# A change to a kernel

A Trainium2 kernel in raw Bass. Each change is traced through the code before it is run; then its result is given, and at the end why.

## The inputs

From the reference program:

~~~python
D_MODEL = 1024
BATCH = 1
SEQ = 1024
DEPTH = 1
CHUNK = 64
GDN_DK = 128
GDN_DV = 128
GDN_HEADS = D_MODEL // GDN_DV
GDN_QK_W = GDN_HEADS * GDN_DK
GDN_V_W = GDN_HEADS * GDN_DV
GDN_CONV = 4
GDN_CONV_W = 2 * GDN_QK_W + GDN_V_W
L2_EPS = 1e-6
RMS_EPS = 1e-6
SWA_HEAD_DIM = 64
SWA_Q_HEADS = D_MODEL // SWA_HEAD_DIM
SWA_KV_HEADS = 2
SWA_GROUP = SWA_Q_HEADS // SWA_KV_HEADS
SWA_Q_W = SWA_Q_HEADS * SWA_HEAD_DIM
SWA_KV_W = SWA_KV_HEADS * SWA_HEAD_DIM
WINDOW = 128
WIN_CHUNKS = WINDOW // CHUNK
N_BUCKETS = 32
MAX_DISTANCE = 128
PROJ_SIZES = (GDN_CONV_W, GDN_V_W, GDN_HEADS, GDN_HEADS, SWA_Q_W, SWA_KV_W, SWA_KV_W, D_MODEL, D_MODEL)
PROJ_WIDTH = sum(PROJ_SIZES)
N_GROUPS = 4
EXPERTS_PER_GROUP = 8
N_EXPERTS = N_GROUPS * EXPERTS_PER_GROUP
TOP_K = 2
EXPERT_FF = D_MODEL // 2
EXPERT_BLOCK = 256
LN_EPS = 1e-5
DEEPNORM_ALPHA = (2 * DEPTH) ** 0.25
DEEPNORM_BETA = (8 * DEPTH) ** -0.25
kernel_name = 'hybrid_gdn_swa_sink_hmoe_deepnorm_block'
~~~

The reference program's inputs, by name, type and shape:

~~~text
x: float32 [1, 1024, 1024]
c: float32 [1, 1024]
ln_in_g: float32 [1024]
ln_in_b: float32 [1024]
rel_bias: float32 [32, 16]
w_ada: float32 [1, 1024, 6144]
b_ada: float32 [1, 6144]
w_in: float32 [1, 1024, 7440]
conv_w: float32 [1, 4, 3072]
a_log: float32 [1, 8]
dt_bias: float32 [1, 8]
gdn_norm_w: float32 [1, 128]
sinks: float32 [1, 16]
w_out: float32 [1, 1024, 1024]
ln1_g: float32 [1, 1024]
ln1_b: float32 [1, 1024]
w_group: float32 [1, 1024, 4]
b_group: float32 [1, 4]
w_router: float32 [1, 1024, 32]
b_router: float32 [1, 32]
w_gate: float32 [1, 32, 1024, 512]
w_up: float32 [1, 32, 1024, 512]
w_down: float32 [1, 32, 512, 1024]
ln2_g: float32 [1, 1024]
ln2_b: float32 [1, 1024]
~~~

## The kernel

This version passes the check below. Parts that the changes do not touch are left out, as marked.

~~~python
from contextlib import ExitStack
import numpy as np
import concourse.bass as bass
from concourse import mybir
F32 = mybir.dt.float32
F16 = mybir.dt.float16
U32 = mybir.dt.uint32
I32 = mybir.dt.int32
ALU = mybir.AluOpType
ACT = mybir.ActivationFunctionType
X = mybir.AxisListType.X
P = 128
# ... lines 13 to 16 left out
CHUNK = 64
H = 8
# ... lines 19 to 22 left out
LEVELS = 6
# ... lines 24 to 38 left out
for _name, _w in (("ident", P), ("ones", P), ("cum", P), ("chunk_ones", P), ("half", 2 * P), ("ident_chunk", CHUNK), ("mask_t", CHUNK),
                  ("mask_s", CHUNK), ("level", LEVELS * CHUNK), ("before", P), ("iota", P), ("token", 2 * TC),
# ... lines 41 to 57 left out
def constants():
# ... lines 59 to 70 left out
    put("ident_chunk", (ic == jc) * 1.0)
    put("mask_t", np.where(jc >= ic, 0.0, -BIG))
    put("mask_s", np.where(ic > jc, 0.0, -BIG))
    put("level", np.concatenate([((ic >> (k + 1) == jc >> (k + 1)) & ((ic >> k) % 2 == 1) & ((jc >> k) % 2 == 0)) * 1.0
                                 for k in range(LEVELS)], 1))
# ... lines 76 to 101 left out
class Memory:
# ... lines 103 to 113 left out
    def const(self, name, rows=P):
        a, w = CONST[name]
        return self.table[0:rows, a:a + w]
# ... lines 117 to 156 left out
        last = pe.matmul(m.ps[:, 2 * j + half, :], m.gate16[n % 2][:, j, wp, k, :], m.u[:, up, k, half * 512:half * 512 + 512],
                         start=(t == 0), stop=(t == 3 * KC - 1))
    if end == 6 * KC:
        last.then_inc(m.gate_mm, 1)
def prepare(nc, m, a):
# ... lines 162 to 164 left out
    with ExitStack() as ctx:
# ... lines 166 to 192 left out
        ps = m.ps
# ... lines 194 to 216 left out
        def _(pe):
            pe.wait_ge(table_in, 16)
            pe.wait_ge(vecs_in, 32)
            pe.transpose(ps[:, 0, 0:VEC_N], vec_rows[:], m.const("ident")[0:VEC_N, 0:VEC_N])
            pe.transpose(ps[:, 0, VEC_N:VEC_N + 96], conv_rows[:], m.const("ident")[0:96, 0:96]).then_inc(vecs_t, 1)
# ... lines 222 to 228 left out
            def columns(n):
                pe.wait_ge(row_ok[n], 1)
                for j in range(4 * n, 4 * n + 4):
                    last = pe.transpose(ps[:, 6, j:j + 1], ada_row[0:1, j * P:(j + 1) * P], m.const("ident")[0:1, 0:1])
                last.then_inc(cols_mm, 1)
            def turn(n):
# ... lines 235 to 237 left out
                for c in range(4):
                    last = pe.transpose(ps[:, 2 + n % 4, c * P:(c + 1) * P], x[:, 4 * half + c, k * P:(k + 1) * P], m.const("ident"))
# ... lines 240 to 258 left out
            for j in range(KC):
                last = pe.matmul(ps[:, 6, KC + j:KC + j + 1], part[:, j * P:(j + 1) * P], m.const("ones")[:, 0:1], start=True, stop=True)
# ... lines 261 to 264 left out
            for n in range(4, 2 * KC):
                turn(n)
                keys(n - 4)
                if n == 8:
                    pe.wait_ge(rel_in, 16)
                    pe.wait_ge(rest_in, 16)
                    pe.matmul(ps[0:QH, 7, 0:320], rel[:], m.const("one_hot", BUCKETS), start=True, stop=True).then_inc(bias_mm, 1)
# ... lines 272 to 359 left out
def attention(nc, m, a):
# ... lines 361 to 366 left out
    with ExitStack() as ctx:
# ... lines 368 to 384 left out
        ps, sinks = m.ps, m.small[:, 16:32]
# ... lines 386 to 398 left out
        def _(pe):
# ... lines 400 to 440 left out
            def turn(t):
# ... lines 442 to 444 left out
                for h in range(4):
                    for s in range(2):
                        at = (h % 2) * 2 * P + s * P
                        last = pe.transpose(ps[:, 4 + h // 2, at:at + P], pr[:, t % 2, h, s * P:(s + 1) * P], m.const("ident"))
# ... lines 449 to 532 left out
        def _(dve):
# ... lines 534 to 582 left out
            step(nc.vector.tensor_tensor(bias[:], bias[:], m.const("window").rearrange("p (o j) -> p o j", o=1).to_broadcast([P, QH, KEYS]), ALU.add))
# ... lines 584 to 593 left out
def project(nc, m, a):
# ... lines 595 to 600 left out
    with ExitStack() as ctx:
# ... lines 602 to 610 left out
        rows = m.o[:, 6:8, :]
# ... lines 612 to 634 left out
        ps = m.ps
# ... lines 636 to 642 left out
        def _(sp):
# ... lines 644 to 663 left out
            sp.dma_start(rows[:, 0, :], a["ln_in_g"].rearrange("(o d) -> o d", o=1).to_broadcast([P, D])).then_inc(rows_in, 16)
            sp.dma_start(rows[:, 1, :], a["ln_in_b"].rearrange("(o d) -> o d", o=1).to_broadcast([P, D])).then_inc(rows_in, 16)
# ... lines 666 to 702 left out
        def _(pe):
# ... lines 704 to 714 left out
            def extras(p):
                if p in KEYED:
# ... lines 717 to 719 left out
                    for b in range(2):
                        for half in range(2):
                            last = pe.matmul(ps[0:1, 4 + 2 * b + half, :], m.const("ones")[:, 0:1], sq[:, b, half * 512:half * 512 + 512],
                                             start=True, stop=True)
                    last.then_inc(ssq_mm, 1)
                for n in ADA_AT.get(p, ()):
# ... lines 726 to 734 left out
                    pe.matmul(ps[0:1, ada_bank(n), :], m.const("ones")[:, 0:1], part[:, n % 2, :], start=True, stop=True).then_inc(ada_mm, 1)
                if p == 8:
                    pe.wait_ge(g_ok, 1)
                    for n, lhs in enumerate((m.const("cum"), m.const("chunk_ones"), m.const("half")[:, 0:P], m.const("half")[:, P:])):
                        last = pe.matmul(ps[:, 7, n * 64:(n + 1) * 64], lhs, tab[:, :, G, :], start=True, stop=True)
                    last.then_inc(sums_mm, 1)
                if p == 9:
                    pe.wait_ge(ada_ok, 6)
                    pe.wait_ge(tab_ok, 1)
                    pe.transpose(ps[0:TC * H, 5, 0:P], sc[:, 3].rearrange("p c h -> p (c h)"), m.const("ident")).then_inc(gc_t, 1)
                    pe.wait_ge(ssq_in, 16)
                    pe.transpose(ps[:, 6, 0:TC * H], ssq_rows[:], m.const("ident")[0:TC * H, 0:TC * H]).then_inc(ssq_t, 1)
# ... lines 747 to 816 left out
        def _(dve):
# ... lines 818 to 896 left out
            def residual(c):
                if c == 0:
                    dve.wait_ge(rows_in, 32)
                    step(nc.vector.tensor_scalar(rows[:], rows[:], ALPHA, None, ALU.mult))
                    step.settle()
                for h in range(2):
                    dve.wait_ge(z_in[h], 16 * (c + 1))
                    step(nc.vector.tensor_scalar(z[:, h, :], z[:, h, :], m.ln_mv[:, c, 0:1], m.ln_rstd[:, c:c + 1], ALU.subtract, ALU.mult))
                    step.settle()
                    step(nc.vector.tensor_tensor(z[:, h, :], z[:, h, :], rows[:, 0, h * 512:h * 512 + 512], ALU.mult))
                    step.settle()
                    nc.vector.tensor_tensor(z[:, h, :], z[:, h, :], rows[:, 1, h * 512:h * 512 + 512], ALU.add).then_inc(z_ok, 1)
            for p in range(PAIRS):
                if 1 <= p < PAIRS - 1:
                    split_low(p + 1)
                if p in PARTIAL_AT:
                    partial(PARTIAL_AT[p])
                if 2 <= p < 2 + TC:
                    residual(p - 2)
                if p < PAIRS - 1:
                    convolve(p)
                if p == 3:
                    partial(3)
                for n in ADA_AT.get(p - 1, ()):
                    row(n)
                if p == 10:
                    key_scalars()
                if p == 5:
                    nc.vector.memset(eps[:], NORM_EPS).then_inc(eps_ok, 1)
                    softplus_arguments()
                if p == 7:
                    log_decays()
                if p == 9:
                    decay_sums()
        @block.gpsimd
        def _(pool):
            for p in range(POOLED):
                if 2 <= p < 2 + TC:
                    for h in range(2):
                        pool.wait_ge(z_ok, 2 * (p - 2) + h + 1)
                        pool.dma_start(res_view[:, p - 2, h * 512:h * 512 + 512], z[:, h, :]).then_inc(z_out[h], 16)
                if p - 1 in KEYED:
                    for b in range(2):
                        n = (p - 1 - KEYED[0]) * 2 + b
                        pool.wait_ge(ssq_ok, n + 1)
                        pool.dma_start(m.ssq_dram[n:n + 1, :], ssq[:]).then_inc(ssq_out[b], 16)
                if p == 9:
                    for b in range(2):
                        pool.wait_ge(ssq_out[b], 64)
                    pool.dma_start(ssq_rows[:], m.ssq_dram.rearrange("h (c p) -> (h c) p", p=P)).then_inc(ssq_in, 16)
                for b in range(2):
                    n = p * 2 + b
                    pool.wait_ge(silu_ok, n + 1)
                    pool.dma_start(m.qkv_dram[n], silu[:, p % 2, b, :]).then_inc(stored[p % 2][b], 16)
                for n in ADA_AT.get(p - 1, ()):
                    pool.wait_ge(ada_ok, n + 1)
                    pool.dma_start(ada_flat[:, 2 * D + n * 512:2 * D + (n + 1) * 512], row_piece(n)).then_inc(ada_out[n % 2], 16)
            for b in range(2):
                pool.wait_ge(ssq_out[b], 16 * 4)
                pool.wait_ge(z_out[b], 16 * TC)
                pool.wait_ge(ada_out[b], 16 * 3)
def delta_rule(nc, m, a):
    with ExitStack() as ctx:
        tiles = m.tiles
        gb = m.gb
        eg = m.yb[:, 0:2, :].rearrange("p s (h t) -> p s h t", h=H)
        wide = lambda name: m.sb(name, [P, H, P], ctx=ctx)
        chunked = lambda name: m.sb(name, [P, H, CHUNK], ctx=ctx)
        xs, ds_, dt_, ln = chunked("decay_steps"), chunked("decay_s"), chunked("decay_t"), chunked("minus_lower")
        cm, at = m.sb("level_parts", [P, 2, H, CHUNK], ctx=ctx), m.sb("attention_t", [P, 2, H, CHUNK], ctx=ctx)
        t_, tt, nsb, ttb, ttw = chunked("inverse"), chunked("inverse_t"), chunked("level_product"), chunked("inverse_t_beta"), chunked("inverse_t_gc")
        vt, kt, kd, u, vn = wide("v_rows"), wide("k_rows"), wide("k_decayed"), wide("u_rows"), wide("v_new")
        s_, sg, orow = wide("state"), wide("state_decayed"), wide("output_rows")
        wq = m.sb("w_and_q", [P, 2, H, P], ctx=ctx)
        tab, egl = m.tab, m.egl
        G, GC, NBETA, EKD, BG, BETA = range(6)
        sems = {n: m.sem("delta_" + n) for n in (
            "x_ok ds_ok dt_ok scaled_ok kk_mm qk_mm "
            "ln_ok cm_ok t0_ok tt_mm tt0_ok n_mm n_ok x_mm tt_ok t_ok at_ok tok_mm v_ok k_ok kd_ok ttb_ok ttw_ok u_mm u_ok w_mm w_ok "
            "qg_ok sg_ok v_mm vn_ok dstate_mm s_ok o_mm o_row_ok o_t o_ok dve").split()}
        S = lambda name: sems[name]
        qkv_in = m.tile_in
        gb_in, eg_in = m.gb_in, [m.sem(f"delta_eg_in{side}") for side in range(2)]
        LAST_PAIR = 11
        raw, acc = m.raw, m.o[:, 0:2, :]
        last_silu = m.o[:, 4:6, :]
        conv = m.vecs[:, VEC_N:].rearrange("p (t n) -> p t n", t=4)
# ... lines 984 to 989 stand in the diff
        heads = lambda g: slice(4 * g, 4 * g + 4)
        at8 = lambda h: slice(h * CHUNK, (h + 1) * CHUNK)
        at4 = lambda h, half=0: slice(half * 256 + (h % 4) * CHUNK, half * 256 + (h % 4 + 1) * CHUNK)
        wide4 = lambda h: slice((h % 4) * P, (h % 4 + 1) * P)
        qkv = m.qkv_dram.rearrange("n p t -> p n t")
        gc_view = m.gc_dram.rearrange("(c h) x t -> c h x t", c=TC)
        col = lambda c, j, hs=slice(0, H): tab[:, c, j, hs].rearrange("p (h o) -> p h o", o=1)
        scalars = lambda c, j, n: col(c, j).to_broadcast([P, H, n])
        over = lambda name, k=0: m.const(name)[:, k * CHUNK:(k + 1) * CHUNK].rearrange("p (o t) -> p o t", o=1).to_broadcast([P, H, CHUNK])
        LAST = TC - 1
        block = ctx.enter_context(nc.Block())
        @block.sync
        def _(sp):
            def load_queries_keys(c):
                if c >= 2:
                    sp.wait_ge(S("tok_mm"), 2 * (c - 1))
                    sp.wait_ge(S("qg_ok"), c - 1)
                sp.dma_start(tiles[:, c % 2, 0:2 * H], qkv[:, 0:2 * H, c * P:(c + 1) * P]).then_inc(qkv_in[c % 2], 16)
            def load_values(c):
                sp.dma_start(tiles[:, c % 2, 2 * H:], qkv[:, 2 * H:, c * P:(c + 1) * P]).then_inc(v_in[c % 2], 16)
            def load_decays(c):
                if c >= 2:
                    sp.wait_ge(S("x_ok"), c - 1)
                    sp.wait_ge(S("qg_ok"), c - 1)
                if c >= 1:
                    for s in range(2):
                        sp.dma_start(gb[rows[s], c % 2], gc_view[c:c + 1, :, 0, rows[s]].to_broadcast([CHUNK, H, CHUNK])).then_inc(gb_in[c % 2], 16)
                sp.dma_start(eg[:, c % 2], gc_view[c:c + 1, :, 1, :].to_broadcast([P, H, P])).then_inc(eg_in[c % 2], 16)
            load_decays(0)
            load_decays(1)
            for b in range(2):
                sp.wait_ge(m.silu_ok, 2 * LAST_PAIR + b + 1)
                sp.dma_start(m.qkv_dram[2 * LAST_PAIR + b], last_silu[:, b, :]).then_inc(m.late_out, 16)
            sp.wait_ge(m.late_out, 16 * 6)
            load_values(0)
            load_values(1)
            for c in range(2, TC):
                load_decays(c)
                load_queries_keys(c)
                load_values(c)
                if c == 2:
                    load_gates(m, a, sp, 0)
        @block.tensor
        def _(pe):
            def similarities(c):
                side = c % 2
                pe.wait_ge(qkv_in[side], (c // 2 + 1) * 16)
                if c >= 1:
                    pe.wait_ge(S("tt_ok"), c * 10)
                    pe.wait_ge(S("t_ok"), c * 8)
                for b, first, signal in ((2, 8, "kk_mm"), (3, 0, "qk_mm")):
                    for h in range(H):
                        for r in rows:
                            last = pe.matmul(ps[r, b, at8(h)], tiles[:, side, 8 + h, r], tiles[:, side, first + h, r], start=True, stop=True)
                    last.then_inc(S(signal), 1)
            def solutions(c):
                pe.wait_ge(S("ttb_ok"), c + 1)
                pe.wait_ge(S("v_ok"), c + 1)
                for h in range(H):
                    for r in rows:
                        last = pe.matmul(ps[r, 4 + h // 4, wide4(h)], ttb[r, h, :], vt[r, h, :], start=True, stop=True)
                last.then_inc(S("u_mm"), 1)
                pe.wait_ge(S("ttw_ok"), c + 1)
                pe.wait_ge(S("k_ok"), c + 1)
                pe.wait_ge(S("kd_ok"), c + 1)
                for h in range(H):
                    for s, r in enumerate(rows):
                        last = pe.matmul(ps[:, 6 + s, at8(h)], kt[r, h, :], ttw[r, h, :], start=True, stop=True)
                last.then_inc(S("w_mm"), 1)
# ... lines 1059 to 1069 stand in the diff
                for g in range(2):
                    if k == 1:
                        pe.wait_ge(S("tt0_ok"), c * 2 + g + 1)
# ... lines 1073 to 1080 stand in the diff
                    pe.wait_ge(S("at_ok"), c + 1)
                for g in range(2):
                    pe.wait_ge(S("n_ok"), c * 10 + 2 * (k - 1) + g + 1)
# ... lines 1084 to 1095 stand in the diff
                if c >= 1:
                    pe.wait_ge(S("s_ok"), c * 2 + 1)
                for h in range(H):
                    last = pe.transpose(ps[:, 4 + h // 4, wide4(h)], tiles[:, c % 2, 16 + h, :], m.const("ident"))
                last.then_inc(S("tok_mm"), 1)
            def key_rows(c):
                if c >= 1:
                    pe.wait_ge(S("o_ok"), c)
                for h in range(H):
                    last = pe.transpose(ps[:, 6 + h // 4, wide4(h)], tiles[:, c % 2, 8 + h, :], m.const("ident"))
                last.then_inc(S("tok_mm"), 1)
            def turn_output(c):
                pe.wait_ge(S("o_row_ok"), c * 2 + 2)
                for h in range(H):
                    last = pe.transpose(ps[:, 6 + h // 4, wide4(h)], orow[:, h, :], m.const("ident"))
                last.then_inc(S("o_t"), 1)
            def read_state(c, s):
                if s == 0:
                    pe.wait_ge(S("u_ok"), c + 1)
                    pe.wait_ge(S("w_ok"), c + 1)
                    pe.wait_ge(S("qg_ok"), c + 1)
                pe.wait_ge(S("s_ok"), c * 2 + s + 1)
                for h in range(H):
                    last = pe.matmul(ps[:, 4 + 2 * s + h // 4, wide4(h)], wq[:, s, h, :], s_[:, h, :], start=(h % 4 == 0), stop=False,
                                     skip_group_check=True)
                    if h % 4 == 3:
                        last.then_inc(S("v_mm"), 1)
            def write_state(c, s):
                r = rows[s]
                pe.wait_ge(S("vn_ok"), c * 2 + s + 1)
                if not (c == LAST and s == 1):
                    if s == 1:
                        pe.wait_ge(S("o_row_ok"), c * 2 + 1)
                    for h in range(H):
                        last = pe.matmul(ps[:, 6 - 2 * s + h // 4, wide4(h)], kd[r, h, :], vn[r, h, :], start=True, stop=True)
                    last.then_inc(S("dstate_mm"), 1)
                for h in range(H):
                    last = pe.matmul(ps[rows[1 - s], 4 + 2 * s + h // 4, wide4(h)], at[r, c % 2, h, :], vn[r, h, :], start=False, stop=True,
                                     skip_group_check=True)
                last.then_inc(S("o_mm"), 1)
            for c in range(TC):
                similarities(c)
                if c >= 1:
                    solutions(c - 1)
                turn(c)
                if c >= 1:
                    read_state(c - 1, 0)
                level(c, 1)
                if c >= 1:
                    write_state(c - 1, 0)
                level(c, 2)
                if c >= 1:
                    read_state(c - 1, 1)
                level(c, 3)
                if c >= 1:
                    write_state(c - 1, 1)
                level(c, 4)
                if c >= 1:
                    turn_output(c - 1)
                if c >= 1:
                    value_rows(c)
                level(c, 5)
                if c == 0:
                    value_rows(c)
                key_rows(c)
            solutions(LAST)
            pe.wait_ge(m.gate_lo, 3)
            pe.wait_ge(S("tt_ok"), TC * 10)
            for s in range(2):
                gate_products(nc, m, pe, 0, 0, 24 * s, 24 * s + 12)
                read_state(LAST, s)
                gate_products(nc, m, pe, 0, 0, 24 * s + 12, 24 * s + 24)
                write_state(LAST, s)
            turn_output(LAST)
        @block.scalar
        def _(act):
            def decays(c):
                act.wait_ge(S("x_ok"), c + 1)
                nc.scalar.activation(ds_[:], ds_[:], ACT.Exp).then_inc(S("ds_ok"), 1)
                nc.scalar.activation(dt_[:], dt_[:], ACT.Exp).then_inc(S("dt_ok"), 1)
            def solutions(c):
                act.wait_ge(S("u_mm"), c + 1)
                for g in range(2):
                    last = nc.scalar.activation(u[:, heads(g), :], ps4(4 + g), ACT.Identity)
                last.then_inc(S("u_ok"), 1)
                act.wait_ge(S("w_mm"), c + 1)
                for s in range(2):
                    last = nc.scalar.activation(wq[:, s, :, rows[s]], ps8(6 + s), ACT.Identity)
                last.then_inc(S("w_ok"), 1)
            def turn(c):
                for g in range(2):
                    act.wait_ge(S("tt_mm"), c * 2 + g + 1)
                    nc.scalar.activation(tt[:, heads(g), :], part4(g, 0), ACT.Identity).then_inc(S("tt0_ok"), 1)
            def level(c, k):
                for g in range(2):
                    act.wait_ge(S("n_mm"), c * 10 + 2 * (k - 1) + g + 1)
                    nc.scalar.activation(nsb[:, heads(g), :], part4(g, 0), ACT.Identity).then_inc(S("n_ok"), 1)
            def token_rows(c):
                for n, (dst, b, signal) in enumerate(((vt, 4, "v_ok"), (kt, 6, "k_ok"))):
                    act.wait_ge(S("tok_mm"), c * 2 + n + 1)
                    if n == 1:
                        act.wait_ge(S("kd_ok"), c + 1)
                    for g in range(2):
                        last = nc.scalar.activation(dst[:, heads(g), :], ps4(b + g), ACT.Identity)
                    last.then_inc(S(signal), 1)
            def output_rows(c, s):
                r = rows[1 - s]
                act.wait_ge(S("o_mm"), c * 2 + s + 1)
                nc.scalar.activation(orow[r].rearrange("p (b h) t -> p b (h t)", b=2), ps[r, 4 + 2 * s:6 + 2 * s, :], ACT.Identity
                                     ).then_inc(S("o_row_ok"), 1)
            def output(c):
                act.wait_ge(S("o_t"), c + 1)
                turned = ps[:, 6:8, :].rearrange("p b (h t) -> p (b h) t", h=4)
                for s in range(2):
                    last = nc.scalar.activation(m.o[:, :, c * P + s * CHUNK:c * P + (s + 1) * CHUNK], turned[:, :, rows[1 - s]], ACT.Identity)
                last.then_inc(S("o_ok"), 1)
            def last_rows(b):
                act.wait_ge(m.conv_ok, 2 * LAST_PAIR + b + 1)
                nc.scalar.activation(last_silu[:, b, :], acc[:, b, :], ACT.Silu).then_inc(m.silu_ok, 1)
            decays(0)
            for c in range(TC):
                if c >= 1:
                    solutions(c - 1)
                turn(c)
                for k in range(1, 5):
                    level(c, k)
                    if c == 0 and k in (1, 4):
                        last_rows(k // 4)
                    if c == LAST - 1 and k < 4:
                        split_gates_high(nc, m, act, 0, slice(k - 1, k))
                    if c >= 1 and k % 2 == 0:
                        output_rows(c - 1, k // 2 - 1)
                if c < LAST:
                    decays(c + 1)
                level(c, 5)
                if c >= 1:
                    output(c - 1)
                token_rows(c)
            solutions(LAST)
            for s in range(2):
                output_rows(LAST, s)
            output(LAST)
        @block.vector
        def _(dve):
            step = Steps(dve, S("dve"))
            nc.vector.memset(s_[:], 0.0).then_inc(S("s_ok"), 1)
            def decays(c):
                dve.wait_ge(gb_in[c % 2], 32 * (c // 2 + 1))
                step(nc.vector.tensor_tensor(xs[:], scalars(c, GC, CHUNK), gb[:, c % 2], ALU.subtract))
                step.settle()
                step(nc.vector.tensor_tensor(ds_[:], xs[:], over("mask_s"), ALU.min))
                nc.vector.scalar_tensor_tensor(dt_[:], xs[:], -1.0, over("mask_t"), ALU.mult, ALU.min).then_inc(S("x_ok"), 1)
            def scale_decays(c):
                dve.wait_ge(S("ds_ok"), c + 1)
                nc.vector.tensor_tensor(ds_[:], ds_[:], scalars(c, NBETA, CHUNK), ALU.mult).then_inc(S("scaled_ok"), 1)
            def part(c, k):
                if k >= 3:
                    dve.wait_ge(S("n_mm"), c * 10 + 2 * (k - 2))
                nc.vector.tensor_tensor(cm[:, k % 2], ln[:], over("level", k), ALU.mult).then_inc(S("cm_ok"), 1)
            def lower(c):
                dve.wait_ge(S("scaled_ok"), c + 1)
                dve.wait_ge(S("kk_mm"), c + 1)
                nc.vector.tensor_tensor(ln[:], ps8(2), ds_[:], ALU.mult).then_inc(S("ln_ok"), 1)
# ... lines 1259 to 1265 stand in the diff
                if c >= 2:
                    dve.wait_ge(S("o_mm"), 2 * (c - 1))
                nc.vector.tensor_tensor(at[:, c % 2], ps8(3), dt_[:], ALU.mult).then_inc(S("at_ok"), 1)
            def level(c, k):
                if k < LEVELS - 1:
                    if k == 1:
                        dve.wait_ge(S("t0_ok"), c + 1)
# ... lines 1273 to 1281 stand in the diff
                    last = nc.vector.tensor_tensor(kd[:, heads(g), :], ps4(6 + g), col(c, EKD, heads(g)).to_broadcast([P, 4, P]), ALU.mult)
                last.then_inc(S("kd_ok"), 1)
            def scale_inverse(c):
                dve.wait_ge(S("tt_ok"), c * 10 + 10)
                nc.vector.tensor_tensor(ttb[:], tt[:], scalars(c, BETA, CHUNK), ALU.mult).then_inc(S("ttb_ok"), 1)
                nc.vector.tensor_tensor(ttw[:], tt[:], scalars(c, BG, CHUNK), ALU.mult).then_inc(S("ttw_ok"), 1)
            def new_values(c, s):
                r = rows[s]
                for g in range(2):
                    dve.wait_ge(S("v_mm"), c * 4 + 2 * s + g + 1)
                    last = nc.vector.tensor_tensor(vn[r, heads(g), :], u[r, heads(g), :], ps[r, 4 + 2 * s + g, :].rearrange("p (h t) -> p h t", h=4), ALU.subtract)
                last.then_inc(S("vn_ok"), 1)
            def new_state(c, s):
                dve.wait_ge(S("dstate_mm"), c * 2 + s + 1)
                dve.wait_ge(S("sg_ok"), c * 2 + s + 1)
                for g in range(2):
                    last = nc.vector.tensor_tensor(s_[:, heads(g), :], ps4(6 - 2 * s + g), sg[:, heads(g), :], ALU.add)
                last.then_inc(S("s_ok"), 1)
            def convolve_last(b, t):
                n = 2 * LAST_PAIR + b
                last = nc.vector.scalar_tensor_tensor(acc[:, b, :], raw[:, b, 1 + t:1 + t + T], conv[:, t, n:n + 1],
                                                      acc[:, b, :], ALU.mult, ALU.add)
                if t < 2:
                    step(last)
                    step.settle()
                else:
                    last.then_inc(m.conv_ok, 1)
            decays(0)
            scale_decays(0)
            for c in range(TC):
                lower(c)
                if c == 0:
                    for t in range(3):
                        convolve_last(0, t)
                if c >= 1:
                    new_values(c - 1, 0)
                level(c, 1)
                if c == LAST - 1:
                    split_gates_low(nc, m, dve, 0, slice(0, 1))
                if c >= 1:
                    new_state(c - 1, 0)
                if c == 0:
                    convolve_last(1, 0)
                level(c, 2)
                if c == 0:
                    convolve_last(1, 1)
                if c == LAST - 1:
                    split_gates_low(nc, m, dve, 0, slice(1, 2))
                if c >= 1:
                    new_values(c - 1, 1)
                level(c, 3)
                if c == 0:
                    convolve_last(1, 2)
                if c == LAST - 1:
                    split_gates_low(nc, m, dve, 0, slice(2, 3))
                if c < LAST:
                    decays(c + 1)
                if c >= 1:
                    new_state(c - 1, 1)
                level(c, 4)
                level(c, 5)
                scale_inverse(c)
                decayed_keys(c)
                if c < LAST:
                    scale_decays(c + 1)
            new_values(LAST, 0)
            new_state(LAST, 0)
            new_values(LAST, 1)
        @block.gpsimd
        def _(pool):
            def state(c, s):
                pool.wait_ge(S("s_ok"), c * 2 + s + 1)
                g = egl[:, s, c, :].rearrange("p (h o) -> p h o", o=1)
                nc.gpsimd.tensor_tensor(sg[:], s_[:], g.to_broadcast([P, H, P]), ALU.mult).then_inc(S("sg_ok"), 1)
            def queries(c):
                pool.wait_ge(eg_in[c % 2], (c // 2 + 1) * 16)
                pool.wait_ge(qkv_in[c % 2], (c // 2 + 1) * 16)
                if c >= 1:
                    pool.wait_ge(S("dstate_mm"), c * 2)
                for s, r in enumerate(rows):
                    last = nc.gpsimd.tensor_tensor(wq[:, s, :, rows[1 - s]], tiles[:, c % 2, 0:H, r], eg[:, c % 2, :, r], ALU.mult)
                last.then_inc(S("qg_ok"), 1)
            pool.wait_ge(S("n_ok"), 4)
# ... lines 1365 to 1370 left out
def merge(nc, m, a):
    LAST = H - 1
    with ExitStack() as ctx:
# ... lines 1374 to 1405 left out
        ps = m.ps
# ... lines 1407 to 1460 left out
        def _(pe):
            def norms(n):
# ... lines 1463 to 1465 left out
                for half in range(2):
                    last = pe.matmul(ps[:, 6 + half, :], m.const("ones"), sq[:, half * 512:half * 512 + 512], start=True, stop=True)
# ... lines 1468 to 1488 left out
            def turn(c):
# ... lines 1490 to 1492 left out
                for k in range(KC):
                    last = pe.transpose(ps[:, 4 + k // 4, (k % 4) * P:(k % 4 + 1) * P], un[:, c % 2, k * P:(k + 1) * P], m.const("ident"))
# ... lines 1495 to 1667 left out
def route(nc, m, a):
    with ExitStack() as ctx:
# ... lines 1670 to 1699 left out
        ps = m.ps
        gl, el = m.logits[:, :, 0:GROUPS], m.logits[:, :, GROUPS:]
        iota = m.const("iota")
        b3 = lambda ap, n: ap.rearrange("p (c o) -> p c o", o=1).to_broadcast([P, ap.shape[1], n])
        over = lambda ap, n: ap.rearrange("p (o e) -> p o e", o=1).to_broadcast([P, n, ap.shape[1]])
# ... lines 1705 to 1715 left out
        def _(pe):
# ... lines 1717 to 1727 left out
            pe.matmul(ps[:, 3, 0:E + 1], nblk_row[:], m.const("before", E)[:, 0:E + 1], start=True, stop=True).then_inc(end_mm, 1)
# ... lines 1729 to 1734 left out
        def _(act):
            nc.scalar.activation(m.ident[:], m.const("ident"), ACT.Identity)
            nc.scalar.activation(m.ident16[:], m.const("ident"), ACT.Identity)
            nc.scalar.copy(before16[:], m.const("before"))
            nc.scalar.copy(ones16[:], m.const("ones")).then_inc(halves, 1)
# ... lines 1740 to 1758 left out
        def _(dve):
# ... lines 1760 to 1763 left out
            tt, ts, stt, red = nc.vector.tensor_tensor, nc.vector.tensor_scalar, nc.vector.scalar_tensor_tensor, nc.vector.tensor_reduce
            def first_max(values, n, top, work, index, onehot):
                then(red(top, values, X, ALU.max))
                then(tt(work, values, b3(top, n), ALU.is_equal))
                then(stt(work, work, -256.0, over(iota[:, 0:n], TC), ALU.mult, ALU.add))
                then(red(index, work, X, ALU.min))
                then(tt(onehot, work, index.rearrange("p (c o) -> p c o", o=1).to_broadcast([P, TC, n]), ALU.is_equal))
            first_max(gl, GROUPS, v[:, 0], g4[:, 0], v[:, 11], g4[:, 1])
            step(tt(g4[:, 2], gl, b3(v[:, 0], GROUPS), ALU.subtract))
# ... lines 1773 to 1775 left out
            then(tt(e32[:, 0].rearrange("p c (g e) -> p c g e", g=GROUPS), el.rearrange("p c (g e) -> p c g e", g=GROUPS),
# ... lines 1777 to 1782 left out
            then(tt(v[:, 4], v[:, 2], v[:, 1], ALU.subtract))
# ... lines 1784 to 1786 left out
            then(tt(cmp8[:], m.const("fill", E), ps[0:E, 1, 0:1].to_broadcast([E, 8]), ALU.is_lt))
# ... lines 1788 to 1792 left out
            then(tt(v[:, 3], v[:, 3], v[:, 6], ALU.mult))
            then(nc.vector.reciprocal(w2[:, :, 0], v[:, 3]))
            step(tt(w2[:, :, 1], w2[:, :, 0], v[:, 5], ALU.mult))
# ... lines 1796 to 1799 left out
            then(stt(e32[:, 3], ranks, float(P), over(cnt[:], TC), ALU.is_ge, ALU.mult))
            then(tt(e32[:, 3], e32[:, 3], ranks, ALU.add))
            then(tt(e32[:, 0:2].rearrange("p k c e -> p k (c e)"), oh[:].rearrange("p k c e -> p k (c e)"),
                    over(e32[:, 3].rearrange("p c e -> p (c e)"), 2), ALU.mult))
# ... lines 1804 to 1811 left out
            for n in range(0, 2 * TC, 4):
                g = slice(n, n + 4)
                tt(eqb[:, g, :], over(iota[:, 0:NB], 4), b3(blk_f[:, g], NB), ALU.is_equal).then_inc(equal, 1)
                step(tt(lhs[:, g, :], over(iota, 4), b3(slot_f[:, g], P), ALU.is_equal))
                dve.wait_ge(equal, n // 4 + 1)
                step.settle()
                tt(rhs[:, g, 0, :], eqb[:, g, :], b3(m.const("token")[:, g], NB), ALU.mult).then_inc(pairs, 1)
# ... lines 1819 to 1823 left out
            step(tt(m.slot_token[:], empty[:], second[:], ALU.subtract))
# ... lines 1825 to 1829 left out
            then(tt(cmpe[:], b3(iota[:, 0:NB - E], E), over(end, NB - E), ALU.is_ge))
            then(red(bx[:, 0, :], cmpe[:], X, ALU.add))
            then(ts(bx[:, 0, :], bx[:, 0, :], float(E - 1), None, ALU.min))
            then(tt(bx[:, 1, :], end[:, E - 1:E].to_broadcast([P, NB - E]), iota[:, 0:NB - E], ALU.is_gt))
# ... lines 1834 to 1849 left out
def experts(nc, m, a, out):
    RING = 4
    HALF = KC // 2
    with ExitStack() as ctx:
# ... lines 1854 to 1866 left out
        S = lambda n: sems[n]
        y_stored = [m.sem("moe_y_stored0"), m.sem("moe_y_stored1")]
        sp_turns, pool_turns = m.sem("moe_sp_turns"), m.sem("moe_pool_turns")
        ps = m.ps
# ... lines 1871 to 1875 left out
        rows = m.tail_rows
# ... lines 1877 to 2153 left out
        def _(dve):
# ... lines 2155 to 2206 left out
            def sums(c):
                zc, yc = m.z1[:, c, :], gated[:, c % 2, :]
                dve.wait_ge(added, c + 1)
                nc.vector.tensor_tensor(yc.rearrange("p (h n) -> p h n", h=2), ps[:, 2 * (c % 4):2 * (c % 4) + 2, :],
                                        rows[:, 2, :].rearrange("p (h n) -> p h n", h=2), ALU.mult).then_inc(sum_used, 1)
# ... lines 2212 to 2220 left out
            def scale(c):
                dve.wait_ge(unit_ok, c + 1)
                step(nc.vector.tensor_tensor(res[:, c % 3, :], res[:, c % 3, :], rows[:, 0, :], ALU.mult))
                step.settle()
                nc.vector.tensor_tensor(res[:, c % 3, :], res[:, c % 3, :], rows[:, 1, :], ALU.add).then_inc(res_ok, 1)
# ... lines 2226 to 2233 left out
def build(nc, a, out):
    with ExitStack() as ctx:
        m = Memory(nc, ctx)
        m.ps = ctx.enter_context(nc.psum_tensor("ps", [P, 8, 512], F32))
# ... lines 2238 to 2255 left out
        with ExitStack() as mid:
# ... lines 2257 to 2295 left out
            m.tail_rows = tail.enter_context(nc.sbuf_tensor("ln2_gate2_rows", [P, 3, D], F32, side="right"))
# ... lines 2297 to 2324 left out
~~~

## The check

Each version is built for the chip and then run in the instruction-level simulator with its race detector on. The run must end, and the outputs must be finite and agree with the reference within bounds. A version can fail by a data race, a semaphore race, a deadlock, NaN or inf, wrong values, a read of memory that it has not written, or a refusal by the build. The simulator fills memory that was never written with NaN and refuses most reads of bytes that still belong to an earlier tile. The race detector takes semaphore waits and drains, with what follows from them, as order. Queue order serves between TensorE's matmuls and transposes, except in the row-tile case below; on another engine it does not order a compute instruction's write after an earlier compute instruction's read, whatever the distance. It also counts as data races, when nothing orders them, two engines on one PSUM bank and 32-partition quadrant, reads included; two matmuls from different row tiles of one tiling mode into one bank and quadrant; and two Pool instructions in which different Q7 cores both read or both write the same 16 partitions, the cores being counted from each operand's start partition. A wait on an engine's compute instruction covers its earlier compute instructions. Most reads of SBUF or PSUM bytes last written under another tensor's name are refused, padding included.

## Change 1, to the kernel above

~~~diff
--- before.py
+++ after.py
@@ -984,6 +984,7 @@
         v_in = [m.sem(f"delta_v_in{side}") for side in range(2)]
         ps = m.ps
         rows = [slice(0, CHUNK), slice(CHUNK, P)]
+        crossed = [(rows[0], rows[1]), (rows[1], rows[0])]
         ps4 = lambda b: ps[:, b, :].rearrange("p (h t) -> p h t", h=4)
         ps8 = lambda b: ps[:, b, :].rearrange("p (h t) -> p h t", h=H)
         part4 = lambda b, half: ps[:, b, half * 256:half * 256 + 256].rearrange("p (h t) -> p h t", h=4)
@@ -1059,11 +1060,11 @@
             def turn(c):
                 pe.wait_ge(S("t0_ok"), c + 1)
                 if c >= 1:
-                    pe.wait_ge(S("n_ok"), c * 10)
+                    pe.wait_ge(S("tt_ok"), c * 10)
                 for g in range(2):
                     for h in range(4 * g, 4 * g + 4):
-                        for r in rows:
-                            last = pe.matmul(ps[r, g, at4(h)], t_[r, h, :], m.const("ident_chunk")[r, :], start=True, stop=True)
+                        for r, q in crossed:
+                            last = pe.matmul(ps[r, g, at4(h)], t_[q, h, :], m.const("ident_chunk")[q, :], start=True, stop=True)
                     last.then_inc(S("tt_mm"), 1)
             def level(c, k):
                 pe.wait_ge(S("cm_ok"), c * 5 + k)
@@ -1073,8 +1074,8 @@
                     else:
                         pe.wait_ge(S("tt_ok"), c * 10 + 2 * (k - 2) + g + 1)
                     for h in range(4 * g, 4 * g + 4):
-                        for r in rows:
-                            last = pe.matmul(ps[r, g, at4(h)], cm[r, k % 2, h, :], tt[r, h, :], start=True, stop=True)
+                        for r, q in crossed:
+                            last = pe.matmul(ps[q, g, at4(h)], cm[r, k % 2, h, :], tt[r, h, :], start=True, stop=True)
                     last.then_inc(S("n_mm"), 1)
                 if k == 1:
                     pe.wait_ge(S("ln_ok"), c + 1)
@@ -1084,12 +1085,11 @@
                     if k > 1:
                         pe.wait_ge(S("t_ok"), c * 8 + 2 * (k - 2) + g + 1)
                     for h in range(4 * g, 4 * g + 4):
-                        for r in rows:
-                            last = pe.matmul(ps[r, 2 + g, at4(h)], t_[r, h, :], nsb[r, h, :], start=True, stop=True)
-                    if k < LEVELS - 1:
-                        for h in range(4 * g, 4 * g + 4):
-                            for r in rows:
-                                last = pe.matmul(ps[r, 2 + g, at4(h, 1)], nsb[r, h, :], t_[r, h, :], start=True, stop=True)
+                        for r, q in crossed:
+                            last = pe.matmul(ps[r, g, at4(h)], t_[q, h, :], nsb[q, h, :], start=True, stop=True)
+                        if k < LEVELS - 1:
+                            for r, q in crossed:
+                                last = pe.matmul(ps[q, 2 + g, at4(h)], nsb[q, h, :], t_[q, h, :], start=True, stop=True)
                     last.then_inc(S("x_mm"), 1)
             def value_rows(c):
                 pe.wait_ge(v_in[c % 2], (c // 2 + 1) * 16)
@@ -1259,7 +1259,9 @@
                 dve.wait_ge(S("ln_ok"), c + 1)
                 step(nc.vector.tensor_tensor(cm[:, 0], ln[:], over("level", 0), ALU.mult))
                 step.settle()
-                nc.vector.tensor_tensor(t_[:], cm[:, 0], over("ident_chunk"), ALU.add).then_inc(S("t0_ok"), 1)
+                for r, q in crossed:
+                    last = nc.vector.tensor_tensor(t_[q], cm[r, 0], over("ident_chunk")[r], ALU.add)
+                last.then_inc(S("t0_ok"), 1)
                 part(c, 1)
                 dve.wait_ge(S("qk_mm"), c + 1)
                 dve.wait_ge(S("dt_ok"), c + 1)
@@ -1273,9 +1275,9 @@
                     part(c, k + 1)
                 for g in range(2):
                     dve.wait_ge(S("x_mm"), c * 10 + 2 * (k - 1) + g + 1)
-                    nc.vector.tensor_tensor(tt[:, heads(g), :], part4(2 + g, 0), tt[:, heads(g), :], ALU.add).then_inc(S("tt_ok"), 1)
+                    nc.vector.tensor_tensor(tt[:, heads(g), :], part4(g, 0), tt[:, heads(g), :], ALU.add).then_inc(S("tt_ok"), 1)
                     if k < LEVELS - 1:
-                        nc.vector.tensor_tensor(t_[:, heads(g), :], part4(2 + g, 1), t_[:, heads(g), :], ALU.add).then_inc(S("t_ok"), 1)
+                        nc.vector.tensor_tensor(t_[:, heads(g), :], part4(2 + g, 0), t_[:, heads(g), :], ALU.add).then_inc(S("t_ok"), 1)
             def decayed_keys(c):
                 dve.wait_ge(S("tok_mm"), c * 2 + 2)
                 for g in range(2):
~~~

### Trace

1. The diff, hunk by hunk.
- Hunk 1 adds `crossed`, the pairs (0:64, 64:128) and (64:128, 0:64).
- Hunk 2, PE `turn`: the wait `n_ok >= c*10` becomes `tt_ok >= c*10`. Operands come from partitions `q`, and the output goes to `ps[r, g, at4(h)]`.
- Hunk 3, PE `level`, first product: operands on `r`, output to `ps[q, g, at4(h)]`.
- Hunk 4, PE `level`, second products: the `tt` update reads `q` and writes `ps[r, g, at4(h)]`, formerly bank `2+g`. The `t_` update reads `q` and writes `ps[q, 2+g, at4(h)]`, columns 0:256 instead of 256:512.
- Hunk 5, DVE `lower`: `t_` is built in two halves, `t_[q]` from `cm[r, 0]` and `ident_chunk[r]`, with `t0_ok` on the last.
- Hunk 6, DVE `level`: `tt` adds `part4(g, 0)` and `t_` adds `part4(2 + g, 0)`.

2. Layout of values. Chunk A lies on rows 0:64 and chunk B on rows 64:128 in `cm`, `ln` and `tt`. After hunk 5, `t_` holds A on 64:128 and B on 0:64.
- `turn` with r=0:64, q=64:128 computes `t_[64:128]^T @ I`, which is A transposed, into `ps[0:64]`. ACT copies it to `tt[0:64]`, the straight layout.
- The table line `(ic == jc)` appears to span 128 rows, since the old code read `[r, :]` for both halves. The same two slices are read now.
- The first product reads `cm[r]` and `tt[r]` (A on 0:64) and writes `ps[64:128]`, so `nsb` is crossed like `t_`.
- The `tt` update reads `t_[q]` and `nsb[q]`, the same chunk, and writes `ps[r]`, matching straight `tt`.
- The `t_` update writes `ps[q]`, matching crossed `t_`.
- `scale_inverse` reads only `tt`. The arithmetic is unchanged.

3. Is hunk 5 legal? Both SBUF inputs, `cm[r, 0]` and `over("ident_chunk")[r]`, start on the same partition, 0 or 64. The Trainium skill, "VectorE: DVE Perf Modes", says the back end compares the start partitions of the SBUF inputs and refuses a mismatch. These match. The output starts 64 partitions away. `step.settle()` orders the `cm[:, 0]` write before both reads. The two writes are disjoint, and `t0_ok` on the second covers the first.

4. Row tiles within one group. A matmul with operands on 0:64 and one with operands on 64:128 are different row tiles. In `turn`, row tile 64 writes quadrants 0-1 of bank g and row tile 0 writes quadrants 2-3. Inside each changed loop the two tiles use different quadrants. The question moves to successive groups on one bank, where the old code always paired row tile r with quadrants r.

5. Banks 0 and 1, c=0, k=1.
- `turn`: quadrants 0-1 written by tile 64. ACT reads after `tt_mm` and raises `tt0_ok` to 1, 2.
- The first product waits `tt0_ok >= g+1` and writes `ps[q]` from tile r. For r=0:64, tile 0 writes quadrants 2-3, the same pairing as `turn`.
- The `tt` update waits `n_ok >= g+1`, raised by the ACT read of `part4(g, 0)`, then writes `ps[r]` from tile q, again crossed.
All three groups pair tile 64 with quadrants 0-1 and tile 0 with quadrants 2-3.

6. The new DVE reader of banks 0 and 1. It waits `x_mm >= c*10 + 2*(k-1) + g + 1`. The next PE write of bank g, at k+1, waits `tt_ok >= c*10 + 2*(k-1) + g + 1`, which is that read's increment: 1, 2 at c=0, k=2; 37, 38 at c=3, k=5. Across tiles, `turn(c)` now waits `tt_ok >= c*10`, the k=5 read of bank 1. The dropped `n_ok >= c*10` wait follows from it through `x_mm`. ACT against DVE on bank g: the ACT read at k precedes `n_ok`, then `x_mm`, then the DVE read. The DVE read precedes `tt_ok`, then `n_mm`, then the next ACT read. This holds.

7. Banks 2 and 3 against `similarities`. That group writes `ps[r, b, at8(h)]` from `tiles[:, side, 8+h, r]`, with K=128, a different tiling mode. Before any level write the code waits `ln_ok` and `at_ok >= c+1` at k=1, which follow the DVE reads of `ps8(2)` and `ps8(3)`. In the other direction, `similarities(c)` waits `t_ok >= c*8`, the last read at k=4: 8 at c=1, 56 at c=7. The `t_` update is straight, tile q to quadrants q. Rewriting bank `2+g` at k waits `t_ok >= c*8 + 2*(k-2) + g + 1`, the previous read. DVE reads columns 0:256, exactly those written. At k=5 these banks are neither written nor read.

8. Do neighbouring matmuls on different banks collide? For each h, the order is tile 64 to bank g quadrants 0-1, tile 0 to bank g quadrants 2-3, tile 64 to bank `2+g` quadrants 2-3, tile 0 to bank `2+g` quadrants 0-1. Every bank and quadrant has one row tile.

9. Does `x_mm` still cover the whole group? The increment sits on the last matmul, from tile 0, while the one before it comes from tile 64. The Trainium skill, "TensorE: Matmul & The Clock Gate", states that matmuls start and end in program order, so one increment on the last is sound. The check also lets a wait cover earlier instructions of that engine. The count stays ten per tile.

10. SBUF hazards on `t_`, `nsb` and `tt`.
- `lower(c)` writes `t_` after waiting on `kk_mm >= c+1`. That follows `similarities(c)`, which waited `tt_ok >= c*10` and `t_ok >= c*8`, and `kk_mm` covers the earlier PE reads of `t_`.
- ACT rewrites `nsb` heads g after `n_mm`, which follows `tt_ok` of k-1 and so `x_mm` of that group.
- ACT rewrites `tt` in `turn(c)` after `tt_mm`. PE has passed `solutions(c-1)` and its `ttw_ok` wait, so the reads in `scale_inverse` are done.
- DVE updates `t_` after `x_mm` and, at k=1, `t0_ok`. For k>1 the PE wait on `t_ok` leads to `x_mm`.

11. The tail. `gate_products` writes `m.ps[:, 2 * j + half, :]`, so banks from 0 upward, and now DVE reads banks 0 and 1 at k=5. The line `pe.wait_ge(S("tt_ok"), TC * 10)` stands before it. TC is 8 from 1024/128, so 80 is the final read of bank 1. That count also covers the earlier DVE reads of banks 2 and 3 at k=4. The body of `gate_products` is mostly left out.

12. Written bits. Every changed matmul has `start=True, stop=True`. The open accumulation in `read_state` and `write_state` lives in banks 4 to 7, which the change does not touch. A start clears bits rather than data, so earlier heads in the bank survive.

13. Deadlock. The new wait `tt_ok >= c*10` was already passed in `similarities(c)`. No other wait value changed, and no allocation grows.

14. Weighing. Values, counts and bank pairings agree on every trip run. The riskiest new access is the DVE read of banks 0 and 1, shared with ACT and rewritten by PE. It is closed by `tt_ok >= c*10 + 2*(k-2) + g + 1` in `level` and `tt_ok >= c*10` in `turn`. The remaining doubt is the builder's acceptance of 64-row operands with outputs shifted by 64 partitions. For the matmuls the tile position follows the start partitions, and 0 and 64 are legal. The forecast is a pass.

Verdict before the run: it passes the check (chance of passing: 85 in 100).

### Result

The version passed the check. It also gave the right result on a Trainium2 chip.

## Why change 1 passed

A near version failed with a data race:

~~~text
PsumBankConflict: PSUM bank conflict (core 0): DVE READ(ps) and the earlier PE WRITE(ps) both use PSUM bank 2, partitions 0-31, and nothing orders them: the earlier instruction is PE instruction #2634 and engine DVE is only synchronized with PE instructions through #2625.
Prior Instruction I-5431 :  PE Matmult out=[dt.float32@ps_set+1408:[[4096, 64], [1, 64]]] in=[dt.float32@level_product_set+33152:[[512, 64], [1, 64]], dt.float32@inverse_set+33152:[[512, 64], [1, 64]]] start_tensor_calc=True stop_tensor_calc=True tile_size=(64, 64) tile_position=(64, 0) 
[cut]
~~~

From that version to this one:

~~~diff
--- before.py
+++ after.py
@@ -1061,5 +1061,5 @@
                 pe.wait_ge(S("t0_ok"), c + 1)
                 if c >= 1:
-                    pe.wait_ge(S("n_ok"), c * 10)
+                    pe.wait_ge(S("tt_ok"), c * 10)
                 for g in range(2):
                     for h in range(4 * g, 4 * g + 4):
@@ -1087,8 +1087,8 @@
                     for h in range(4 * g, 4 * g + 4):
                         for r, q in crossed:
-                            last = pe.matmul(ps[r, 2, at4(h, g)], t_[q, h, :], nsb[q, h, :], start=True, stop=True)
+                            last = pe.matmul(ps[r, g, at4(h)], t_[q, h, :], nsb[q, h, :], start=True, stop=True)
                         if k < LEVELS - 1:
                             for r, q in crossed:
-                                last = pe.matmul(ps[q, 3, at4(h, g)], nsb[q, h, :], t_[q, h, :], start=True, stop=True)
+                                last = pe.matmul(ps[q, 2 + g, at4(h)], nsb[q, h, :], t_[q, h, :], start=True, stop=True)
                     last.then_inc(S("x_mm"), 1)
             def value_rows(c):
@@ -1276,7 +1276,7 @@
                 for g in range(2):
                     dve.wait_ge(S("x_mm"), c * 10 + 2 * (k - 1) + g + 1)
-                    nc.vector.tensor_tensor(tt[:, heads(g), :], part4(2, g), tt[:, heads(g), :], ALU.add).then_inc(S("tt_ok"), 1)
+                    nc.vector.tensor_tensor(tt[:, heads(g), :], part4(g, 0), tt[:, heads(g), :], ALU.add).then_inc(S("tt_ok"), 1)
                     if k < LEVELS - 1:
-                        nc.vector.tensor_tensor(t_[:, heads(g), :], part4(3, g), t_[:, heads(g), :], ALU.add).then_inc(S("t_ok"), 1)
+                        nc.vector.tensor_tensor(t_[:, heads(g), :], part4(2 + g, 0), t_[:, heads(g), :], ALU.add).then_inc(S("t_ok"), 1)
             def decayed_keys(c):
                 dve.wait_ge(S("tok_mm"), c * 2 + 2)
~~~

The risk lies in which PSUM bank each head group's level update uses. `x_mm` rises once per group `g`, and DVE reads group 0 after `x_mm >= c*10 + 2*(k-1) + 1` while PE goes straight on to group 1. The deciding rule, stated in the check and in the Trainium skill, "PSUM — Partial Sum Buffer", is that two engines collide on one bank and quadrant even at disjoint columns.

The near version wrote `ps[r, 2, at4(h, g)]` and read `part4(2, g)`, so both groups shared bank 2. The message shows a PE write from `level_product` and `inverse` into bank 2, partitions 0-31, `tile_position=(64, 0)`, at #2634, while DVE is synchronized only through #2625. That write is group 1's: its offset 1408 is 2*512 + 384, and column 384 of bank 2 is `at4(6, 1)`, head 6. The read's operands are not printed, but the DVE read of bank 2 that waits only for group 0's `x_mm` is `part4(2, 0)`.

Here `ps[r, g, at4(h)]` and `ps[q, 2 + g, at4(h)]` give group 0 banks 0 and 2 and group 1 banks 1 and 3. The original also kept groups apart, with bank `2 + g`. Since DVE now reads banks 0 and 1, the writes of `turn` must follow `tt_ok >= c*10`, a count `similarities(c)` has already awaited on the PE queue. The chip run also gave the right result.

The trace in hindsight. Steps 6 to 8 decided it: each bank `g` and `2 + g` has its reader tied to its own group's `x_mm`, and rewrites wait on `tt_ok` and `t_ok`. The trace never asked outright whether PE's group 1 writes overlap DVE's group 0 read, the near version's fault.

Step 6 shifts the meaning of k: its formula takes k as the level of the read, while "1, 2 at c=0, k=2; 37, 38 at c=3, k=5" takes k as the level of the write. Read that way the numbers stand, since the wait before the last write is 30 + 2*(5-2) + g + 1 = 37, 38. 

Steps 2 ("appears to span 128 rows") and 11 (TC as 8, `gate_products`) rested on left-out lines. The result settles the doubts of steps 3 and 14: outputs shifted by 64 partitions built and ran correctly on the chip.

To carry over. When matmul outputs are moved between PSUM banks and a semaphore rises per group, check that the bank and quadrant another engine reads after group g's increment is not written by group g+1 with nothing to order that write after the read. Disjoint columns of one bank do not separate them.
